# A change to a kernel

A Trainium2 kernel in raw Bass for eight cores. Each change is traced through the code before it is run; then its result is given, and at the end why.

## The inputs

From the reference program:

~~~python
D_MODEL = 1024
BATCH = 8
SEQ = 4096
DEPTH = 2
HEAD_DIM = 64
N_HEADS_A = 6
N_HEADS_C = 6
WIDTH_A = N_HEADS_A * HEAD_DIM
WIDTH_C = N_HEADS_C * HEAD_DIM
WIDTH_B = D_MODEL - WIDTH_A - WIDTH_C
POOL_WINDOWS = (2, 4, 8, 16)
N_POOL_GROUPS = len(POOL_WINDOWS)
POOL_GROUP_DIM = WIDTH_B // N_POOL_GROUPS
DILATED_CONFIGS = ((128, 1), (512, 4), (2048, 16))
GRID_W = 64
NA_ROWS_MAX = 8
NA_COLS = 16
D_FF = -(-(8 * D_MODEL) // (3 * 256)) * 256
PROJ_WIDTH = 3 * WIDTH_A + WIDTH_B + 3 * WIDTH_C
EPS = 1e-6
NEG = -1e30
def setup_inputs(seed: int = 0) -> dict:
    key = jax.random.key(seed)
    ks = jax.random.split(key, 16)
    f32 = jnp.float32
    nrm = lambda k, shape, sc: jax.random.normal(k, shape, f32) * sc
    return {
        "x": nrm(ks[0], (BATCH, SEQ, D_MODEL), 1.0),
        "c": nrm(ks[1], (BATCH, D_MODEL), 1.0),
        "w_ada": nrm(ks[2], (DEPTH, D_MODEL, 6 * D_MODEL), D_MODEL ** -0.5),
        "b_ada": nrm(ks[3], (DEPTH, 6 * D_MODEL), 0.02),
        "norm_mix": 1.0 + nrm(ks[4], (DEPTH, D_MODEL), 0.05),
        "w_in": nrm(ks[5], (DEPTH, D_MODEL, PROJ_WIDTH), D_MODEL ** -0.5),
        "norm_a_out": 1.0 + nrm(ks[6], (DEPTH, WIDTH_A), 0.05),
        "norm_c_out": 1.0 + nrm(ks[7], (DEPTH, WIDTH_C), 0.05),
        "w_pool": nrm(ks[8], (DEPTH, N_POOL_GROUPS, POOL_GROUP_DIM, POOL_GROUP_DIM), POOL_GROUP_DIM ** -0.5),
        "pool_scale": 1.0 + nrm(ks[9], (DEPTH, WIDTH_B), 0.1),
        "rpb": nrm(ks[10], (DEPTH, N_HEADS_C, 2 * NA_ROWS_MAX - 1, 2 * NA_COLS - 1), 0.1),
        "w_out": nrm(ks[11], (DEPTH, D_MODEL, D_MODEL), D_MODEL ** -0.5),
        "norm_ffn": 1.0 + nrm(ks[12], (DEPTH, D_MODEL), 0.05),
        "w_ffn_in": nrm(ks[13], (DEPTH, D_MODEL, 2 * D_FF), D_MODEL ** -0.5),
        "w_ffn_out": nrm(ks[14], (DEPTH, D_FF, D_MODEL), D_FF ** -0.5),
        "norm_final": 1.0 + nrm(ks[15], (D_MODEL,), 0.05),
    }
~~~

## The kernel

This version passes the check below. Parts that the changes do not touch are left out, as marked.

~~~python
import numpy as np
import concourse.bass as bass
import concourse.mybir as mybir
from concourse.bass_utils import run_bass_kernel_spmd
F32 = mybir.dt.float32
BF16 = mybir.dt.bfloat16
AF = mybir.ActivationFunctionType
ALU = mybir.AluOpType
S_ = 4096
D_ = 1024
DFF = 2816
NJ = DFF // 128
PW = 2560
EPS = 1e-6
NEGB = -30000.0
NCOL = 8 + 2 * 8
QK_COLS = (0, 128, 256, 384, 512, 640, 1408, 1536, 1664, 1792, 1920, 2048)
Q_SCALE = (0.125, 0.125, 0.125, 1.0, 1.0, 1.0, 0.125, 0.125, 0.125, 1.0, 1.0, 1.0)
def host_constants():
    j = np.arange(128)[:, None]
    c = np.arange(256)[None, :]
    rel = (c - 64) - j
# ... lines 23 to 48 left out
DIL = (1, 4, 16)
N_SEG = 53
SEG_BASE = (0, 17, 37)
def a_groups():
    return [(bi, d, c, g) for bi, d in enumerate(DIL) for c in range(d) for g in range((S_ // d) // 256)]
def block_span(d, b):
    n = S_ // d
    q0 = max(0, b * 128 - 64)
    q1 = min(n, b * 128 + 192)
    return q0, q1, q0 - (b * 128 - 64)
def seg_span(d, sg):
    if d == 16:
        return 0, 256
    return max(0, 256 * sg - 64), min(S_ // d, 256 * sg + 192)
def seg_index(bi, d, c, sg):
    return SEG_BASE[bi] + c * (1, 5, 1)[bi] + sg
# ... lines 65 to 78 left out
def closed_segments(d, g):
    if d == 16:
        return [0]
    return [g, g + 1] if g == S_ // d // 256 - 1 else [g]
def seg_done_wait(n):
    return (True, n + 1) if n < 17 else (False, n - 16)
# ... lines 85 to 121 left out
def pool_pieces(tt):
    out = []
    for b in range(max(0, 4 * tt - 1), min(32, 4 * tt + 5)):
        qa = max(128 * b - 8, 512 * tt)
        qb = min(128 * b + 136, 512 * tt + 512)
        out.append((b, qa - 512 * tt, qb - 512 * tt, qa - (128 * b - 8)))
    return out
def build_nc():
    nc = bass.Bass("TRN2", target_bir_lowering=False, dynamic_dma_scratch_size=2048)
    dt_in = lambda n, s, d=F32: nc.dram_tensor(n, s, d, kind="ExternalInput").ap()
# ... lines 132 to 146 left out
    y_out = nc.dram_tensor("y", [S_, D_], F32, kind="ExternalOutput").ap()
    dscr = lambda n, s, d: nc.dram_tensor(n, s, d, kind="Internal").ap()
    qk_scr = dscr("qk_scr", [12, 128, S_], BF16)
    v_scr = dscr("v_scr", [2, S_, 576], BF16)
    den_scr = dscr("den_scr", [2, 2, S_], F32)
    rec_scr = dscr("rec_scr", [2, 2, S_], F32)
    xs1 = dscr("xs1", [S_, D_], F32)
    wi_scr = dscr("wi_scr", [2, D_, 2 * DFF], BF16)
    win_scr = dscr("win_scr", [D_, PW], BF16)
    wo_scr = dscr("wo_scr", [2, DFF, D_], BF16)
    ada_scr = dscr("ada_scr", [6, D_], F32)
    mix_scr = dscr("mix_scr", [8, 128, S_], BF16)
    place = [(nc.sbuf_base + 63) // 64 * 64]
    def sb(name, shape, dt):
        n = 2 if dt == BF16 else 4
        for s in shape[1:]:
            n *= s
        t = nc.alloc_sbuf_tensor_at(name, shape, dt, offset=place[0])
        place[0] += (n + 63) // 64 * 64
        return t
    psall = nc.alloc_psum_tensor("psall", [128, 8 * 512], F32)
# ... lines 168 to 190 left out
    wst = sb("wst", [128, D_], F32)
    hf = sb("hf", [128, D_], F32)
    hb = [sb("hb%d" % i, [128, D_], BF16) for i in range(2)]
    band = sb("band_sb", [128, 3, 4, 144], F32)
    wpf = sb("wpf", [128, 2, 128], F32)
    wpb = sb("wpb", [128, 2, 128], BF16)
    xts = [sb("xt%d" % i, [128, 4, D_], F32) for i in range(2)]
    hTs = [sb("hT%d" % i, [128, 8, 512], BF16) for i in range(2)]
    qst = [sb("qst%d" % i, [128, 512], BF16) for i in range(4)]
    vst = [sb("vst%d" % i, [128, 4, 9, 64], BF16) for i in range(2)]
    utok = [sb("utok%d" % i, [128, 4, 256], F32) for i in range(3)]
    pd = [sb("pd%d" % i, [128, 512], BF16) for i in range(2)]
    pst = [sb("pst%d" % i, [128, 512], BF16) for i in range(2)]
    place[0] = stage0
    QT = [sb("QT%d" % i, [128, S_], BF16) for i in range(2)]
    KT = [sb("KT%d" % i, [128, S_], BF16) for i in range(2)]
    Vd = [sb("Vd%d" % i, [128, 32, 192], BF16) for i in range(3)]
    BA = sb("BA", [128, 3, 6, 512], BF16)
    EC = sb("EC", [128, 6, 23 * 64], BF16)
    ET = [sb("ET%d" % i, [128, 2, 512], BF16) for i in range(3)]
    PT = [sb("PT%d" % i, [128, 2, 512], BF16) for i in range(3)]
    mixst = sb("mixst", [128, S_], BF16)
    Rc = sb("Rc", [128, 64], F32)
    acc0 = sb("acc0", [128, 2, S_], F32)
    at_acc1 = place[0]
    acc = [acc0, sb("acc1", [128, 2, S_], F32)]
    place[0] = at_acc1
    rpst = [sb("rpst%d" % i, [128, 23 * 64], F32) for i in range(2)]
    cmk = sb("cmk", [128, 23 * 64], BF16)
    place[0] = stage0
    xt3s = [sb("xt3_%d" % i, [128, 4, D_], F32) for i in range(2)]
    mxs = [sb("mx%d" % i, [128, 8, 512], BF16) for i in range(2)]
    h2f = sb("h2f", [128, D_], F32)
    fot = [sb("fot%d" % i, [128, 512], F32) for i in range(2)]
    adaw3 = [sb("adaw3_%d" % i, [128, 512], F32) for i in range(2)]
    at_nfb = place[0]
    nfb = sb("nfb_sb", [128, D_], F32)
    place[0] = at_nfb
    adac3 = sb("adac3", [128, D_], F32)
    h2 = sb("h2", [128, 4, D_], BF16)
    hT3 = sb("hT3", [128, 8, 512], BF16)
    actb = sb("actb", [128, NJ, 512], BF16)
    wis = [sb("wis%d" % i, [128, 2, 8, 512], BF16) for i in range(2)]
    wosb = sb("wosb", [128, NJ, D_], BF16)
    sil = [sb("sil%d" % i, [128, 512], F32) for i in range(2)]
    osq = [sb("osq%d" % i, [128, 3, 512], BF16) for i in range(2)]
    ssqf = sb("ssqf", [128, 4], F32)
    rsf = sb("rsf", [128, 4], F32)
    rsm = sb("rsm", [128, 8], F32)
    sem = nc.alloc_semaphore
    s_stage = sem("stage_done")
    s_const = sem("const_pool")
# ... lines 243 to 268 left out
    s_qk, s_av = [sem("qk_in%d" % i) for i in range(2)], [sem("v_in%d" % i) for i in range(3)]
    s_sc, s_ex, s_pt, s_pv = sem("score_pe"), sem("exp_act"), sem("p_dve"), sem("pv_pe")
    s_sgA, s_sgD = sem("seg_act"), sem("seg_dve")
    s_cD, s_cO = sem("c_den_act"), sem("c_out_dve")
    s_den, s_rc, s_rec, s_ro, s_rb = sem("den_out"), sem("den_in"), sem("recip_dve"), sem("rec_out"), sem("rec_in")
    s_nrm, s_mxo = sem("norm_dve"), sem("mix_out")
    s_x3 = [[sem("x3_in%d_%d" % (i, s)) for s in range(4)] for i in range(2)]
    s_x3o = [[sem("x3_out%d_%d" % (i, s)) for s in range(4)] for i in range(2)]
# ... lines 277 to 288 left out
    AG, CG = a_groups(), c_groups()
    NA, NC = len(AG), len(CG)
    NG = 3 * NA + 3 * NC
    PAIR_BASE = [p * NA for p in range(3)] + [3 * NA + p * NC for p in range(4)]
    MIX_ROW = (0, 1, 2, 5, 6, 7)
    NP1 = 22 + 7 * 26 + 4
    def pair_of(i):
        p = i // NA if i < 3 * NA else 3 + (i - 3 * NA) // NC
        return p, i - PAIR_BASE[p]
    def tile_base(tt):
        return 0 if tt == 0 else 22 + 26 * (tt - 1)
    def v_base(tt):
        return tile_base(tt) + (14 if tt == 0 else 16)
    PROJ_AT = {4 + 2 * q: q for q in range(8)}
    SQ_AT = {4 * s + 7: s for s in range(4)}
    ADA0 = (G1, SC2, SH2, G2)
    ADA1 = (SC1, SH1, G1, SC2, SH2, G2)
    def quad_done(n):
        t, q = divmod(n, 6)
        return t * 22 + min(22, 4 * (q + 1))
    def proj_bank(tt, q):
        return 0 if tt == 0 and q % 2 == 1 else 4
    def sync_engine():
        e = nc.sync
        n_stage = 0
        def stage_end():
            nonlocal n_stage
            n_stage += 1
            e.drain().then_inc(s_stage, 1)
            e.wait_ge(s_stage, 5 * n_stage)
        e.dma_start(out=cols[:, :], in_=colpack).then_inc(s_cols, 16)
        n_aqk, n_cqk = 0, 0
        for l in range(2):
            x_src = x_in if l == 0 else xs1
            e.dma_start(out=wpf[:, :, :], in_=w_pool[l]).then_inc(s_wp, 16)
            def load_x(tt):
                if tt >= 2:
                    e.wait_ge(s_h, 4 * (l * 8 + tt - 1))
                e.dma_start(out=xts[tt % 2][:, :, :], in_=x_src[tt * 512:(tt + 1) * 512, :].rearrange("(s p) d -> p s d", p=128)).then_inc(s_x[tt % 2], 16)
# ... lines 328 to 340 left out
            else:
                load_x(0)
                e.dma_start(out=A1b[:, :], in_=ada_scr[0:1, :].broadcast_to([128, D_])).then_inc(s_a1in, 16)
                e.dma_start(out=sh1b[:, :], in_=ada_scr[1:2, :].broadcast_to([128, D_])).then_inc(s_a1in, 16)
                e.dma_start(out=nmb[0][:, :], in_=norms[1, 0]).then_inc(s_nm[0], 16)
                e.wait_ge(s_winc, 16 * 8)
# ... lines 347 to 351 left out
            if l == 1:
                for v, dst in ((2, g1b), (3, A2b), (4, sh2b), (5, g2b)):
                    e.dma_start(out=dst[:, :], in_=ada_scr[v:v + 1, :].broadcast_to([128, D_])).then_inc(s_a2in, 16)
            def load_wout(k):
                n = l * 8 + k
                if n > 0:
                    e.wait_ge(s_wout, n)
                e.dma_start(out=wst[:, :], in_=w_out[l, k * 128:(k + 1) * 128, :]).then_inc(s_wst, 16)
            def evicted(g):
                if g % 2 == 0:
                    e.wait_ge(s_evD, g // 2 + 1)
                else:
                    e.wait_ge(s_evA, (g + 1) // 2)
            def store_pool(tt, g):
                for ch in range(2):
                    evicted(l * NP1 + g + ch)
                    e.dma_start(out=mix_scr[3 + ch, :, tt * 512:(tt + 1) * 512], in_=pst[ch][:, :]).then_inc(s_pst[ch], 16)
# ... lines 369 to 387 left out
            for i in range(2):
                e.wait_ge(s_vst[i], 16 * 8 * (l + 1))
                e.wait_ge(s_pst[i], 16 * 8 * (l + 1))
            stage_end()
            def load_qk(p):
                qi, ki = (p, 3 + p) if p < 3 else (3 + p, 6 + p)
                if p >= 2:
                    e.wait_ge(s_sc, l * NG + PAIR_BASE[p - 1])
                e.dma_start(out=QT[p % 2][:, :], in_=qk_scr[qi]).then_inc(s_qk[p % 2], 16)
                e.dma_start(out=KT[p % 2][:, :], in_=qk_scr[ki]).then_inc(s_qk[p % 2], 16)
            def load_v(p, bi):
                d = DIL[bi]
                src = v_scr[0][:, p * 192:(p + 1) * 192].rearrange("(jb q r) f -> q r jb f", r=d, q=128)
                for r in range(d):
                    e.dma_start(out=Vd[bi][:, r * (32 // d):(r + 1) * (32 // d), :], in_=src[:, r, :, :]).then_inc(s_av[bi], 16)
            def load_vc(p):
                e.dma_start(out=Vd[p][:, :, :], in_=v_scr[1][:, p * 192:(p + 1) * 192].rearrange("(t q) f -> q t f", q=128)).then_inc(s_av[p], 16)
            def bounce(p):
                P = l * 6 + p
                sl = p % 2
                if p < 3:
                    e.wait_ge(s_sgA, 17 * (l * 3 + p + 1))
                    e.wait_ge(s_sgD, 36 * (l * 3 + p + 1))
                else:
                    e.wait_ge(s_cD, 8 * (l * 3 + p - 2))
                    e.wait_ge(s_cO, 8 * (l * 3 + p - 2))
                for h in range(2):
                    e.dma_start(out=den_scr[sl, h:h + 1, :].rearrange("h (a b) -> h a b", a=16),
                                in_=acc[sl][64 - 64 * h:65 - 64 * h, h, :].rearrange("p (a b) -> p a b", a=16)).then_inc(s_den, 16)
                e.wait_ge(s_den, 32 * (P + 1))
                e.dma_start(out=Rc[:, :], in_=den_scr[sl].rearrange("h (s w) -> (h s) w", w=64)).then_inc(s_rc, 16)
                e.wait_ge(s_rec, P + 1)
                e.dma_start(out=rec_scr[sl].rearrange("h (s w) -> (h s) w", w=64), in_=Rc[:, :]).then_inc(s_ro, 16)
                e.wait_ge(s_ro, 16 * (P + 1))
                for h in range(2):
                    e.dma_start(out=acc[sl][64 * h:64 * h + 64, 1 - h, :], in_=rec_scr[sl, h:h + 1, :].broadcast_to([64, S_])).then_inc(s_rb, 16)
            def store_mix(p):
                P = l * 6 + p
                for c in range(4):
                    e.wait_ge(s_nrm, 4 * P + c + 1)
                    e.dma_start(out=mix_scr[MIX_ROW[p], :, c * 1024:(c + 1) * 1024], in_=mixst[:, c * 1024:(c + 1) * 1024]).then_inc(s_mxo, 16)
            load_qk(0)
            load_v(0, 0)
            e.wait_ge(s_av[0], 16 * (l * 4 + 1))
            load_v(0, 1)
# ... lines 433 to 438 left out
            for p in range(6):
                if p > 0:
                    bounce(p - 1)
                    if p + 1 < 6:
                        load_qk(p + 1)
                if p < 3:
                    for bi in range(3):
                        e.wait_ge(s_pv, l * NG + PAIR_BASE[p] + 16 * (bi + 1))
                        if p < 2:
                            load_v(p + 1, bi)
                        else:
                            load_vc(bi)
                        if bi == 1 and p > 0:
                            store_mix(p - 1)
                else:
                    store_mix(p - 1)
            bounce(5)
            store_mix(5)
            e.wait_ge(s_mxo, 16 * 24 * (l + 1))
            stage_end()
            def load_quad(n):
                N = l * 48 + n
                if N >= 2:
                    e.wait_ge(s_fi, quad_done(N - 2))
                q = n % 6
                w = 512 if q < 5 else 256
                for gi in range(2):
                    e.dma_start(out=wis[N % 2][:, gi, :, 0:w], in_=wi_scr[l][:, gi * DFF + q * 512:gi * DFF + q * 512 + w].rearrange("(k p) c -> p k c", p=128)).then_inc(s_wi[N % 2], 16)
            def load_mix(tt):
                t = l * 8 + tt
                if t >= 2:
                    e.wait_ge(s_op, 8 * (t - 1))
                    e.wait_ge(s_osq, 2 * (t - 1))
                e.dma_start(out=mxs[t % 2][:, :, :], in_=mix_scr[:, :, tt * 512:(tt + 1) * 512].rearrange("k p n -> p k n")).then_inc(s_mx[t % 2], 16)
            def load_x3(tt):
                t = l * 8 + tt
                for s in range(4):
                    if t >= 2:
                        e.wait_ge(s_x3o[t % 2][s], 16 * (t // 2))
                    e.dma_start(out=xt3s[t % 2][:, s, :], in_=x_src[tt * 512 + s * 128:tt * 512 + (s + 1) * 128, :]).then_inc(s_x3[t % 2][s], 16)
            load_mix(0)
            load_x3(0)
            e.wait_ge(s_wic, 16 * 8 * (l + 1))
            load_quad(0)
            load_quad(1)
            e.wait_ge(s_woc, 16 * 4 * (l + 1))
            for part in range(2):
                e.dma_start(out=wosb[:, part * 11:(part + 1) * 11, :],
                            in_=wo_scr[l, part * 1408:(part + 1) * 1408, :].rearrange("(j p) n -> p j n", p=128)).then_inc(s_wo, 16)
            load_mix(1)
            load_x3(1)
            if l == 1:
                e.dma_start(out=nfb[:, :], in_=nfb_in).then_inc(s_nfb, 16)
            for tt in range(8):
                for q in range(2, 6):
                    load_quad(tt * 6 + q)
                if tt + 2 < 8:
                    load_mix(tt + 2)
                if tt + 1 < 8:
                    load_quad(tt * 6 + 6)
                    load_quad(tt * 6 + 7)
                if tt + 2 < 8:
                    load_x3(tt + 2)
            for i in range(2):
                for s in range(4):
                    e.wait_ge(s_x3o[i][s], 16 * 4 * (l + 1))
            stage_end()
    def tensor_engine():
        e = nc.tensor
        n_stage = 0
        def stage_end():
            nonlocal n_stage
            n_stage += 1
            e.drain().then_inc(s_stage, 1)
            e.wait_ge(s_stage, 5 * n_stage)
        e.wait_ge(s_const, 5)
        pt1 = pb[0].bitcast(BF16)
        for l in range(2):
# ... lines 517 to 521 left out
            def spread(v, hv):
                e.wait_ge(s_ap, 8 * (v + 1))
                if 2 * v + hv > 0:
                    e.wait_ge(s_ad, 2 * v + hv)
                e.matmul(pb[1], lhsT=onesf[:, :], rhs=adac[v % 2][:, hv * 512:(hv + 1) * 512], start=True, stop=True).then_inc(s_am, 1)
            def turn(tt, s):
                n = (l * 8 + tt) * 4 + s
                e.wait_ge(s_h, n + 1)
                if n > 0:
                    e.wait_ge(s_hT, n)
                for c in range(8):
                    mm = e.transpose(out=pt1[:, c * 128:(c + 1) * 128], in_=hb[n % 2][:, c * 128:(c + 1) * 128], identity=identb[:, :])
                mm.then_inc(s_tr, 1)
            def bank_free(g):
                if g >= 6:
                    G = l * NP1 + g - 6
                    if g % 2 == 0:
                        e.wait_ge(s_evD, G // 2 + 1)
                    else:
                        e.wait_ge(s_evA, (G + 1) // 2)
            def pooled(tt, g):
                G = l * NP1 + tile_base(min(tt + 1, 7))
# ... lines 544 to 557 left out
            def pool_linear(g):
                for ch in range(2):
                    bank_free(g + ch)
                    G = l * NP1 + g - 2 + ch if g == tile_base(8) + 2 else l * NP1 + g - 10 + ch
                    if ch == 0:
                        e.wait_ge(s_wpb, l + 1)
                        e.wait_ge(s_evD, G // 2 + 1)
                    else:
                        e.wait_ge(s_evA, (G + 1) // 2)
                    e.matmul(pb[2 + (g + ch) % 6], lhsT=wpb[:, ch, :], rhs=pd[ch][:, :], start=True, stop=True).then_inc(s_p1, 1)
# ... lines 568 to 613 left out
            def scores(i):
                p, gi = pair_of(i)
                T = l * NG + i
# ... lines 617 to 621 left out
                Q, K = QT[p % 2], KT[p % 2]
# ... lines 623 to 640 left out
            def values(i):
                p, gi = pair_of(i)
                T = l * NG + i
                e.wait_ge(s_pt, T + 1)
                if p < 3:
# ... lines 646 to 648 left out
                    for bb in range(2):
                        b = 2 * g + bb
                        for sg, qa, qb, opens, closes in block_pieces(d, b):
                            n = seg_index(bi, d, c, sg)
                            N = p * N_SEG + n
# ... lines 654 to 663 left out
                else:
# ... lines 665 to 673 left out
                    if opens and n >= 2:
                        e.wait_ge(s_cD, l * 24 + n - 1)
                        e.wait_ge(s_cO, l * 24 + n - 1)
                    bo, bd = pb[4 + 2 * (n % 2)], pb[5 + 2 * (n % 2)]
                    for bx, (m, off, runs) in enumerate(blocks):
# ... lines 679 to 681 left out
                        for hh, bank in enumerate((bo, bd)):
                            mm = e.matmul(bank[:, o:o + nr * 64], lhsT=Vd[pc][:, m, hh * 64:hh * 64 + 128],
                                          rhs=PT[i % 3][:, hh, off:off + nr * 64], start=first, stop=last, skip_group_check=True)
                mm.then_inc(s_pv, 1)
            scores(0)
            scores(1)
# ... lines 688 to 694 left out
            def row_sums(tt, mi):
                t = l * 8 + tt
                e.wait_ge(s_osq, 2 * t + mi + 1)
                if mi == 0 and tt > 0:
                    e.wait_ge(s_xo, 24 * t)
                if mi == 0 and l == 0 and tt >= 3:
                    e.wait_ge(s_ad3, 2 * min(6, tt - 2))
                for s in range(4):
                    for c in range(3):
                        mm = e.matmul(pb[6][:, (mi * 4 + s) * 2:(mi * 4 + s) * 2 + 2], lhsT=osq[mi][:, c, s * 128:(s + 1) * 128],
                                      rhs=onesb[:, 0:2], start=(c == 0), stop=(c == 2), skip_group_check=True)
                mm.then_inc(s_oss, 1)
            def proj(tt, q):
                t = l * 8 + tt
                s, nh = divmod(q, 2)
                G = t * 8 + q
                b = proj_bank(tt, q)
                if q == 0:
                    e.wait_ge(s_wout, 8 * (l + 1))
                    e.wait_ge(s_mx[t % 2], 16 * (t // 2 + 1))
                    if tt > 0:
                        e.wait_ge(s_fad, 8 * (t - 1))
                if tt > 0 and q > 0:
                    e.wait_ge(s_xo, 3 * G)
                if tt == 0 and q >= 2:
                    e.wait_ge(s_xo, 3 * (G - 1))
                for pq, ks in ((0, (0, 1, 2)), (1, (3, 4)), (2, (5, 6, 7))):
                    if q == 0 and pq == 2:
                        e.wait_ge(s_rm1, t + 1)
                    for k in ks:
                        mm = e.matmul(pb[b + pq], lhsT=mxs[t % 2][:, k, s * 128:(s + 1) * 128],
                                      rhs=wout_sb[:, k, nh * 512:(nh + 1) * 512], start=(k == ks[0]), stop=(k == ks[-1]))
                mm.then_inc(s_op, 1)
            def turn(tt, s):
                t = l * 8 + tt
                e.wait_ge(s_h2, 4 * t + s + 1)
                if 4 * t + s > 0:
                    e.wait_ge(s_hT3, 4 * t + s)
                for c in range(8):
                    mm = e.transpose(out=ptr[:, c * 128:(c + 1) * 128], in_=h2[:, s, c * 128:(c + 1) * 128], identity=identb[:, :])
                mm.then_inc(s_tr3, 1)
            def ffn_in(tt, j):
                t = l * 8 + tt
                n = t * 22 + j
                N = t * 6 + j // 4
                if j % 4 == 0:
                    e.wait_ge(s_wi[N % 2], 32 * (N // 2 + 1))
                if j == 0:
                    e.wait_ge(s_hT3, 4 * (t + 1))
                    e.wait_ge(s_xo, 24 * (t + 1))
                if n >= 2:
                    e.wait_ge(s_sil, n - 1)
                    e.wait_ge(s_act, n - 1)
                for gi in range(2):
                    for k in range(8):
                        mm = e.matmul(pb[(j % 2) * 2 + gi], lhsT=wis[N % 2][:, gi, k, (j % 4) * 128:(j % 4) * 128 + 128], rhs=hT3[:, k, :], start=(k == 0), stop=(k == 7))
                mm.then_inc(s_fi, 1)
            def ffn_out(tt, g):
# ... lines 753 to 765 left out
            def spread3(v, hv):
                e.wait_ge(s_ap3, 16 * (v + 1))
                if 2 * v + hv > 0:
                    e.wait_ge(s_ad3, 2 * v + hv)
                e.matmul(pb[6], lhsT=onesf[:, :], rhs=adac3[:, hv * 512:(hv + 1) * 512], start=True, stop=True).then_inc(s_am3, 1)
            row_sums(0, 0)
            row_sums(0, 1)
            for q in range(8):
                proj(0, q)
            for s in range(4):
                turn(0, s)
            for tt in range(8):
                for j in range(NJ):
                    ffn_in(tt, j)
                    if tt + 1 < 8:
                        if j == 1:
                            row_sums(tt + 1, 0)
                        if j == 2:
                            row_sums(tt + 1, 1)
                        if j in PROJ_AT:
                            proj(tt + 1, PROJ_AT[j])
                for g in range(8):
                    ffn_out(tt, g)
                    if tt + 1 < 8 and 1 <= g <= 4:
                        turn(tt + 1, g - 1)
                    if l == 0 and 1 <= tt <= 6 and g in (2, 4):
                        spread3(tt - 1, g // 2 - 1)
            stage_end()
    def scalar_engine():
        e = nc.scalar
        n_stage = 0
        def stage_end():
            nonlocal n_stage
            n_stage += 1
            e.drain().then_inc(s_stage, 1)
            e.wait_ge(s_stage, 5 * n_stage)
        e.wait_ge(s_cols, 16)
        e.activation(out=cact[:, :], in_=cols[:, 0:8], func=AF.Silu).then_inc(s_cact, 1)
        for l in range(2):
            cb = 8 + 8 * l
            def squares(tt, s):
                n = (l * 8 + tt) * 4 + s
                if s == 0:
                    e.wait_ge(s_x[tt % 2], 16 * (l * 4 + tt // 2 + 1))
                    if n > 0:
                        e.wait_ge(s_ms, l * 8 + tt)
                if n > 0:
                    e.wait_ge(s_sq, n)
                e.activation(out=junk[:, :], in_=xts[tt % 2][:, s, :], func=AF.Square, accum_out=ssq[:, s:s + 1]).then_inc(s_sq, 1)
            def root(tt):
                e.wait_ge(s_ms, l * 8 + tt + 1)
                e.activation(out=rs[:, :], in_=rs[:, :], func=AF.Sqrt).then_inc(s_rt, 1)
            def to_hT(tt, s):
                n = (l * 8 + tt) * 4 + s
                e.wait_ge(s_tr, n + 1)
                if tt >= 2 and s == 0:
                    e.wait_ge(s_p1, l * NP1 + tile_base(tt - 1))
                e.copy(out=hTs[tt % 2][:, :, s * 128:(s + 1) * 128], in_=pb[0].bitcast(BF16).rearrange("p (c n) -> p c n", c=8)).then_inc(s_hT, 1)
            def pool_evict(tt, gp, gl):
                G = l * NP1
                n = l * 8 + tt
                if gp is not None:
                    e.wait_ge(s_p1, G + gp + 2)
                    e.activation(out=pd[1][:, :], in_=pb[2 + (gp + 1) % 6], func=AF.Copy).then_inc(s_evA, 1)
                if gl is not None:
                    e.wait_ge(s_p1, G + gl + 2)
                    if n > 0:
                        e.wait_ge(s_pst[1], 16 * n)
                    e.activation(out=pst[1][:, :], in_=pb[2 + (gl + 1) % 6], func=AF.Copy, scale=cols[:, cb + 4:cb + 5]).then_inc(s_evA, 1)
# ... lines 835 to 839 left out
            for tt in range(8):
                t = l * 8 + tt
                g = tile_base(tt)
                G = l * NP1
# ... lines 844 to 871 left out
            def exps(i):
                p, gi = pair_of(i)
                T = l * NG + i
# ... lines 875 to 886 left out
            def evict(i):
                p, gi = pair_of(i)
                T = l * NG + i
                if p < 3:
                    bi, d, c, g = AG[gi]
                    if bi == 0:
                        e.wait_ge(s_pv, T + 1)
                        if g == 0 and p >= 2:
                            e.wait_ge(s_nrm, 4 * (l * 6 + p - 1))
                        if g == 0 and p == 1:
                            e.wait_ge(s_ecx, 6 * (l + 1))
                        for sg in closed_segments(d, g):
                            N = p * N_SEG + sg
                            q0, q1 = seg_span(d, sg)
                            bank = pb[4 + N % 3].rearrange("p (a q) -> p a q", a=2)
                            e.copy(out=acc[p % 2][:, :, q0:q1], in_=bank[:, :, 0:q1 - q0]).then_inc(s_sgA, 1)
                else:
                    t, _, _, _, closes = CG[gi]
                    if closes:
                        n = (p - 3) * 8 + t
                        e.wait_ge(s_pv, T + 1)
                        if t == 0:
                            e.wait_ge(s_nrm, 4 * (l * 6 + p - 1))
                        e.copy(out=acc[p % 2][:, 1, t * 512:(t + 1) * 512], in_=pb[5 + 2 * (n % 2)]).then_inc(s_cD, 1)
            def table(h):
                e.wait_ge(s_rp[h % 2], 16 * (l * 3 + h // 2 + 1))
                e.activation(out=EC[:, h, :], in_=rpst[h % 2][:, :], func=AF.Exp).then_inc(s_ecx, 1)
# ... lines 914 to 923 left out
            def mix_squares(tt, mi):
                t = l * 8 + tt
                e.wait_ge(s_mx[t % 2], 16 * (t // 2 + 1))
                if t > 0:
                    e.wait_ge(s_oss, 2 * t - 1 + mi)
                e.activation(out=osq[mi][:, :, :], in_=mxs[t % 2][:, 5 * mi:5 * mi + 3, :], func=AF.Square).then_inc(s_osq, 1)
            def mix_root(tt):
                t = l * 8 + tt
                e.wait_ge(s_rm1, t + 1)
                e.activation(out=rsm[:, :], in_=rsm[:, :], func=AF.Sqrt).then_inc(s_rm2, 1)
            def x_squares(tt, s):
                t = l * 8 + tt
                e.wait_ge(s_xo, 24 * t + 6 * (s + 1))
                if t > 0 and s == 0:
                    e.wait_ge(s_ms3, t)
                if 4 * t + s > 0:
                    e.wait_ge(s_sq3, 4 * t + s)
                e.activation(out=junk[:, :], in_=xt3s[t % 2][:, s, :], func=AF.Square, accum_out=ssq[:, s:s + 1]).then_inc(s_sq3, 1)
            def x_root(tt):
                t = l * 8 + tt
                e.wait_ge(s_ms3, t + 1)
                e.activation(out=rs[:, :], in_=rs[:, :], func=AF.Sqrt).then_inc(s_rt3, 1)
            def to_hT3(tt, s):
                t = l * 8 + tt
                e.wait_ge(s_tr3, 4 * t + s + 1)
                if t > 0:
                    e.wait_ge(s_fi, 22 * t)
                e.copy(out=hT3[:, :, s * 128:(s + 1) * 128], in_=pb[7].bitcast(BF16).rearrange("p (c n) -> p c n", c=8)).then_inc(s_hT3, 1)
            def silu(tt, j):
                J = (l * 8 + tt) * 22 + j
                e.wait_ge(s_fi, J + 1)
                if J >= 2:
                    e.wait_ge(s_act, J - 1)
                e.activation(out=sil[J % 2][:, :], in_=pb[(j % 2) * 2], func=AF.Silu).then_inc(s_sil, 1)
            def finish_row(tt, s):
# ... lines 959 to 961 left out
                if l == 1:
# ... lines 963 to 966 left out
                    if n >= 4:
                        e.wait_ge(s_msf, n - 3)
                    e.activation(out=junk[:, :], in_=xt3s[t % 2][:, s, :], func=AF.Square, accum_out=ssqf[:, s:s + 1]).then_inc(s_sqf, 1)
                    e.wait_ge(s_msf, n + 1)
                    e.activation(out=rsf[:, s:s + 1], in_=rsf[:, s:s + 1], func=AF.Sqrt).then_inc(s_rtf, 1)
                    e.wait_ge(s_y, n + 1)
                e.dma_start(out=x_dst[tt * 512 + s * 128:tt * 512 + (s + 1) * 128, :], in_=xt3s[t % 2][:, s, :]).then_inc(s_x3o[t % 2][s], 16)
            mix_squares(0, 0)
            mix_squares(0, 1)
# ... lines 976 to 1004 left out
    def vector_engine():
        e = nc.vector
        n_stage = 0
        def stage_end():
            nonlocal n_stage
            n_stage += 1
            e.drain().then_inc(s_stage, 1)
            e.wait_ge(s_stage, 5 * n_stage)
        e.wait_ge(s_cols, 16)
        e.wait_ge(s_cact, 1)
        for l in range(2):
# ... lines 1016 to 1041 left out
            def vector_half(v, hv):
                what = ADA0[v]
                hs = slice(hv * 512, (hv + 1) * 512)
                e.wait_ge(s_am, 2 * v + hv + 1)
                if what == SC2:
                    e.wait_ge(s_nm[1], 16)
                    e.scalar_tensor_tensor(out=A2b[:, hs], in0=pb[1], scalar=1.0, in1=nmb[1][:, hs], op0=ALU.add, op1=ALU.mult).then_inc(s_ad, 1)
                else:
                    dst = {G1: g1b, SH2: sh2b, G2: g2b}[what]
                    e.tensor_copy(out=dst[:, hs], in_=pb[1]).then_inc(s_ad, 1)
            def out_weight(k):
                n = l * 8 + k
                e.wait_ge(s_wst, 16 * (n + 1))
                if k == 0 and l == 0:
                    e.wait_ge(s_ad, 2)
                if k in (3, 4):
                    e.tensor_tensor(out=wout_sb[:, k, :], in0=wst[:, :], in1=g1b[:, :], op=ALU.mult).then_inc(s_wout, 1)
                else:
                    e.scalar_tensor_tensor(out=wout_sb[:, k, :], in0=wst[:, :], scalar=cols[:, cb + k:cb + k + 1], in1=g1b[:, :],
                                           op0=ALU.mult, op1=ALU.mult).then_inc(s_wout, 1)
            def mean(tt):
                t = l * 8 + tt
                e.wait_ge(s_sq, 4 * (t + 1))
                e.tensor_scalar(out=rs[:, :], in0=ssq[:, :], scalar1=1.0 / D_, scalar2=EPS, op0=ALU.mult, op1=ALU.add).then_inc(s_ms, 1)
            def h_row(tt, s):
                t = l * 8 + tt
                n = 4 * t + s
                if s == 0:
                    e.wait_ge(s_rt, t + 1)
                    e.reciprocal(out=rs[:, :], in_=rs[:, :]).then_inc(s_rs, 1)
                    e.wait_ge(s_rs, t + 1)
                if n > 0:
                    e.wait_ge(s_h, n)
                e.scalar_tensor_tensor(out=hf[:, :], in0=xts[tt % 2][:, s, :], scalar=rs[:, s:s + 1], in1=A1b[:, :], op0=ALU.mult, op1=ALU.mult).then_inc(s_hf, 1)
                e.wait_ge(s_hf, n + 1)
                if n >= 2:
                    e.wait_ge(s_tr, n - 1)
                e.tensor_tensor(out=hb[n % 2][:, :], in0=hf[:, :], in1=sh1b[:, :], op=ALU.add).then_inc(s_h, 1)
            def pool_evict(tt, gp, gl):
                G = l * NP1
                n = l * 8 + tt
                if gp is not None:
                    e.wait_ge(s_p1, G + gp + 1)
                    e.tensor_scalar(out=pd[0][:, :], in0=pb[2 + gp % 6], scalar1=1.0, scalar2=None, op0=ALU.mult).then_inc(s_evD, 1)
                if gl is not None:
                    e.wait_ge(s_p1, G + gl + 1)
                    if n > 0:
                        e.wait_ge(s_pst[0], 16 * n)
                    e.tensor_scalar(out=pst[0][:, :], in0=pb[2 + gl % 6], scalar1=cols[:, cb + 3:cb + 4], scalar2=None, op0=ALU.mult).then_inc(s_evD, 1)
# ... lines 1091 to 1093 left out
            for tt in range(8):
                t = l * 8 + tt
                g = tile_base(tt)
                G = l * NP1
# ... lines 1098 to 1131 left out
            pool_evict(7, tile_base(8), tile_base(8) + 2)
            stage_end()
            def weigh(i):
                p, gi = pair_of(i)
                T = l * NG + i
                e.wait_ge(s_ex, T + 1)
                if T >= 3:
                    e.wait_ge(s_pv, T - 2)
                E, W = ET[i % 3], PT[i % 3]
                if p < 3:
# ... lines 1142 to 1158 left out
            def evict(i):
                p, gi = pair_of(i)
                T = l * NG + i
                if p < 3:
                    bi, d, c, g = AG[gi]
                    if bi > 0:
                        e.wait_ge(s_pv, T + 1)
                        if gi == 16:
                            e.wait_ge(s_sgA, 17 * (l * 3 + p + 1))
                        if gi == 32:
                            e.wait_ge(s_sgD, 36 * (l * 3 + p) + 20)
                        for sg in closed_segments(d, g):
                            n = seg_index(bi, d, c, sg)
                            q0, q1 = seg_span(d, sg)
                            bank = pb[4 + (p * N_SEG + n) % 3].rearrange("p (a q) -> p a q", a=2)
                            dst = acc[p % 2][:, :, c + d * q0:c + d * (q1 - 1) + 1:d]
                            e.tensor_tensor(out=dst, in0=bank[:, :, 0:q1 - q0], in1=dst, op=ALU.add).then_inc(s_sgD, 1)
                else:
                    t, _, _, _, closes = CG[gi]
                    if closes:
                        n = (p - 3) * 8 + t
                        e.wait_ge(s_pv, T + 1)
                        e.tensor_scalar(out=acc[p % 2][:, 0, t * 512:(t + 1) * 512], in0=pb[4 + 2 * (n % 2)], scalar1=1.0, scalar2=None, op0=ALU.mult).then_inc(s_cO, 1)
            def invert(p):
                P = l * 6 + p
                e.wait_ge(s_rc, 16 * (P + 1))
                e.reciprocal(out=Rc[:, :], in_=Rc[:, :]).then_inc(s_rec, 1)
            def normalise(p, c):
                P = l * 6 + p
                if c == 0:
                    e.wait_ge(s_rb, 32 * (P + 1))
                    if p >= 3:
                        e.wait_ge(s_cO, 8 * (l * 3 + p - 2))
                    if P > 0:
                        e.wait_ge(s_mxo, 16 * 4 * P)
                ts = slice(c * 1024, (c + 1) * 1024)
                e.tensor_tensor(out=mixst[:, ts], in0=acc[p % 2][:, 0, ts], in1=acc[p % 2][:, 1, ts], op=ALU.mult).then_inc(s_nrm, 1)
            def table(h):
                e.wait_ge(s_ecx, l * 6 + h + 1)
                if h == 0:
                    e.wait_ge(s_cm, 16 * (l + 1))
                e.tensor_tensor(out=EC[:, h, :], in0=EC[:, h, :], in1=cmk[:, :], op=ALU.mult).then_inc(s_ec, 1)
            weigh(0)
            weigh(1)
            for i in range(2, NG):
                p, gi = pair_of(i)
                weigh(i)
                evict(i - 2)
                if 22 <= i < 46 and i % 4 == 2:
                    table((i - 22) // 4)
                if p > 0 and gi == 14:
                    invert(p - 1)
                if p > 0 and gi in (27, 30, 33, 36):
                    normalise(p - 1, (gi - 27) // 3)
            evict(NG - 2)
            evict(NG - 1)
            invert(5)
            for c in range(4):
                normalise(5, c)
            stage_end()
            def mix_rstd(tt):
                t = l * 8 + tt
                e.wait_ge(s_oss, 2 * (t + 1))
                e.tensor_scalar(out=rsm[:, :], in0=pb[6][:, 0:16].rearrange("p (a q) -> p a q", q=2)[:, :, 0], scalar1=1.0 / 384.0, scalar2=EPS,
                                op0=ALU.mult, op1=ALU.add).then_inc(s_rm1, 1)
            def proj(tt, q):
                t = l * 8 + tt
                xt = xt3s[t % 2]
                if q == 0:
                    e.wait_ge(s_rm2, t + 1)
                    e.reciprocal(out=rsm[:, :], in_=rsm[:, :]).then_inc(s_rm3, 1)
                    e.wait_ge(s_rm3, t + 1)
                s, nh = divmod(q, 2)
                if nh == 0:
                    e.wait_ge(s_x3[t % 2][s], 16 * (t // 2 + 1))
                G = t * 8 + q
                b = proj_bank(tt, q)
                xs = xt[:, s, nh * 512:(nh + 1) * 512]
                e.wait_ge(s_op, G + 1)
                e.scalar_tensor_tensor(out=xs, in0=pb[b], scalar=rsm[:, s:s + 1], in1=xs, op0=ALU.mult, op1=ALU.add).then_inc(s_xo, 1)
                e.wait_ge(s_xo, 3 * G + 1)
                e.tensor_tensor(out=xs, in0=pb[b + 1], in1=xs, op=ALU.add).then_inc(s_xo, 1)
                e.wait_ge(s_xo, 3 * G + 2)
                e.scalar_tensor_tensor(out=xs, in0=pb[b + 2], scalar=rsm[:, 4 + s:5 + s], in1=xs, op0=ALU.mult, op1=ALU.add).then_inc(s_xo, 1)
            def x_mean(tt):
                t = l * 8 + tt
                e.wait_ge(s_sq3, 4 * (t + 1))
                e.tensor_scalar(out=rs[:, :], in0=ssq[:, :], scalar1=1.0 / D_, scalar2=EPS, op0=ALU.mult, op1=ALU.add).then_inc(s_ms3, 1)
            def h2_row(tt, s):
                t = l * 8 + tt
                n = 4 * t + s
                if s == 0:
                    e.wait_ge(s_rt3, t + 1)
                    e.reciprocal(out=rs[:, :], in_=rs[:, :]).then_inc(s_rs3, 1)
                    e.wait_ge(s_rs3, t + 1)
                if n >= 1:
                    e.wait_ge(s_h2, n)
                e.scalar_tensor_tensor(out=h2f[:, :], in0=xt3s[t % 2][:, s, :], scalar=rs[:, s:s + 1], in1=A2b[:, :], op0=ALU.mult, op1=ALU.mult).then_inc(s_h2f, 1)
                e.wait_ge(s_h2f, n + 1)
                if t > 0:
                    e.wait_ge(s_tr3, n - 3)
                e.tensor_tensor(out=h2[:, s, :], in0=h2f[:, :], in1=sh2b[:, :], op=ALU.add).then_inc(s_h2, 1)
            def gated(tt, j):
                J = (l * 8 + tt) * 22 + j
                e.wait_ge(s_sil, J + 1)
                if j == 0 and tt > 0:
                    e.wait_ge(s_fo, 8 * (l * 8 + tt))
                e.tensor_tensor(out=actb[:, j, :], in0=pb[(j % 2) * 2 + 1], in1=sil[J % 2][:, :], op=ALU.mult).then_inc(s_act, 1)
            def ffn_add(tt, g):
                t = l * 8 + tt
                s, nh = divmod(g, 2)
                xs = xt3s[t % 2][:, s, nh * 512:(nh + 1) * 512]
                n = 8 * t + g
                e.wait_ge(s_fo, n + 1)
                if n >= 2:
                    e.wait_ge(s_fad, n - 1)
                e.tensor_tensor(out=fot[n % 2][:, :], in0=pb[4 + g % 2], in1=g2b[:, nh * 512:(nh + 1) * 512], op=ALU.mult).then_inc(s_fog, 1)
                e.wait_ge(s_fog, n + 1)
                e.tensor_tensor(out=xs, in0=fot[n % 2][:, :], in1=xs, op=ALU.add).then_inc(s_fad, 1)
            def last_norm(tt, s):
                n = tt * 4 + s
                xt = xt3s[tt % 2]
                e.wait_ge(s_sqf, n + 1)
                e.tensor_scalar(out=rsf[:, s:s + 1], in0=ssqf[:, s:s + 1], scalar1=1.0 / D_, scalar2=EPS, op0=ALU.mult, op1=ALU.add).then_inc(s_msf, 1)
                e.wait_ge(s_rtf, n + 1)
                e.reciprocal(out=rsf[:, s:s + 1], in_=rsf[:, s:s + 1]).then_inc(s_rsf, 1)
                e.wait_ge(s_rsf, n + 1)
                e.scalar_tensor_tensor(out=xt[:, s, :], in0=xt[:, s, :], scalar=rsf[:, s:s + 1], in1=nfb[:, :], op0=ALU.mult, op1=ALU.mult).then_inc(s_y, 1)
# ... lines 1287 to 1312 left out
    def gpsimd_engine():
        e = nc.gpsimd
        n_stage = 0
        def stage_end():
            nonlocal n_stage
            n_stage += 1
            e.drain().then_inc(s_stage, 1)
            e.wait_ge(s_stage, 5 * n_stage)
# ... lines 1321 to 1333 left out
            def load_ada(n):
                v, k = divmod(n, 8)
                what = ADA0[v]
                if n >= 3:
                    e.wait_ge(s_ap, n - 2)
                e.dma_start(out=adaw[n % 3][:, :], in_=w_ada[0, k * 128:(k + 1) * 128, what * D_:(what + 1) * D_]).then_inc(s_aw[n % 3], 16)
# ... lines 1340 to 1374 left out
                def load_ada3(n):
                    v, kh = divmod(n, 16)
                    k, hv = divmod(kh, 2)
                    c0 = ADA1[v] * D_ + hv * 512
                    if n >= 2:
                        e.wait_ge(s_ap3, n - 1)
                    e.dma_start(out=adaw3[n % 2][:, :], in_=w_ada[1, k * 128:(k + 1) * 128, c0:c0 + 512]).then_inc(s_aw3[n % 2], 16)
# ... lines 1382 to 1421 left out
_CONST = None
def _prep_inputs(x, c, w_ada, b_ada, norm_mix, w_in, norm_a_out, norm_c_out, w_pool, pool_scale, rpb, w_out,
                 norm_ffn, w_ffn_in, w_ffn_out, norm_final):
    global _CONST
    if _CONST is None:
        _CONST = host_constants()
# ... lines 1428 to 1459 left out
def kernel(**inputs):
    in_maps = _prep_inputs(**inputs)
    nc = build_nc()
    res = run_bass_kernel_spmd(nc, in_maps, core_ids=list(range(8)))
    return np.stack([np.asarray(res.results[b]["y"], dtype=np.float32) for b in range(8)], axis=0)
~~~

## The check

Each version is built for the chip and then run in the instruction-level simulator with its race detector on. The run must end, and the outputs must be finite and agree with the reference within bounds. A version can fail by a data race, a semaphore race, a deadlock, NaN or inf, wrong values, a read of memory that it has not written, or a refusal by the build. The simulator fills memory that was never written with NaN and refuses most reads of bytes that still belong to an earlier tile. The race detector takes semaphore waits and drains, with what follows from them, as order. Queue order serves between TensorE's matmuls and transposes, except in the row-tile case below; on another engine it does not order a compute instruction's write after an earlier compute instruction's read, whatever the distance. It also counts as data races, when nothing orders them, two engines on one PSUM bank and 32-partition quadrant, reads included; two matmuls from different row tiles of one tiling mode into one bank and quadrant; and two Pool instructions in which different Q7 cores both read or both write the same 16 partitions, the cores being counted from each operand's start partition. A wait on an engine's compute instruction covers its earlier compute instructions. Most reads of SBUF or PSUM bytes last written under another tensor's name are refused, padding included.

## Change 1, to the kernel above

~~~diff
--- before.py
+++ after.py
@@ -202,10 +202,11 @@
     pd = [sb("pd%d" % i, [128, 512], BF16) for i in range(2)]
     pst = [sb("pst%d" % i, [128, 512], BF16) for i in range(2)]
     place[0] = stage0
-    QT = [sb("QT%d" % i, [128, S_], BF16) for i in range(2)]
-    KT = [sb("KT%d" % i, [128, S_], BF16) for i in range(2)]
-    Vd = [sb("Vd%d" % i, [128, 32, 192], BF16) for i in range(3)]
+    QT0, KT0 = sb("QT0", [128, S_], BF16), sb("KT0", [128, S_], BF16)
+    Vd = [sb("Vd%d" % i, [128, 32, 192], BF16) for i in range(2)]
     BA = sb("BA", [128, 3, 6, 512], BF16)
+    QT, KT = [QT0, sb("QT1", [128, S_], BF16)], [KT0, sb("KT1", [128, S_], BF16)]
+    Vd = Vd + [sb("Vd2", [128, 32, 192], BF16)]
     EC = sb("EC", [128, 6, 23 * 64], BF16)
     ET = [sb("ET%d" % i, [128, 2, 512], BF16) for i in range(3)]
     PT = [sb("PT%d" % i, [128, 2, 512], BF16) for i in range(3)]
@@ -218,7 +219,9 @@
     rpst = [sb("rpst%d" % i, [128, 23 * 64], F32) for i in range(2)]
     cmk = sb("cmk", [128, 23 * 64], BF16)
     place[0] = stage0
-    xt3s = [sb("xt3_%d" % i, [128, 4, D_], F32) for i in range(2)]
+    xt3_0 = sb("xt3_0", [128, 4, D_], F32)
+    wis = [sb("wis%d" % i, [128, 2, 8, 512], BF16) for i in range(2)]
+    xt3s = [xt3_0, sb("xt3_1", [128, 4, D_], F32)]
     mxs = [sb("mx%d" % i, [128, 8, 512], BF16) for i in range(2)]
     h2f = sb("h2f", [128, D_], F32)
     fot = [sb("fot%d" % i, [128, 512], F32) for i in range(2)]
@@ -230,7 +233,6 @@
     h2 = sb("h2", [128, 4, D_], BF16)
     hT3 = sb("hT3", [128, 8, 512], BF16)
     actb = sb("actb", [128, NJ, 512], BF16)
-    wis = [sb("wis%d" % i, [128, 2, 8, 512], BF16) for i in range(2)]
     wosb = sb("wosb", [128, NJ, D_], BF16)
     sil = [sb("sil%d" % i, [128, 512], F32) for i in range(2)]
     osq = [sb("osq%d" % i, [128, 3, 512], BF16) for i in range(2)]
@@ -402,25 +404,31 @@
                     e.dma_start(out=Vd[bi][:, r * (32 // d):(r + 1) * (32 // d), :], in_=src[:, r, :, :]).then_inc(s_av[bi], 16)
             def load_vc(p):
                 e.dma_start(out=Vd[p][:, :, :], in_=v_scr[1][:, p * 192:(p + 1) * 192].rearrange("(t q) f -> q t f", q=128)).then_inc(s_av[p], 16)
-            def bounce(p):
-                P = l * 6 + p
+            def bounce(p, hf=0):
+                B = l * 7 + p + hf
                 sl = p % 2
+                w = 64 if p < 5 else 32
+                ws = slice(w * hf, w * hf + w)
+                q = slice(0, S_) if p < 5 else slice(hf * S_ // 2, (hf + 1) * S_ // 2)
                 if p < 3:
                     e.wait_ge(s_sgA, 17 * (l * 3 + p + 1))
                     e.wait_ge(s_sgD, 36 * (l * 3 + p + 1))
                 else:
-                    e.wait_ge(s_cD, 8 * (l * 3 + p - 2))
-                    e.wait_ge(s_cO, 8 * (l * 3 + p - 2))
+                    done = 8 * (l * 3 + p - 2) - (4 if p == 5 and hf == 0 else 0)
+                    e.wait_ge(s_cD, done)
+                    e.wait_ge(s_cO, done)
                 for h in range(2):
-                    e.dma_start(out=den_scr[sl, h:h + 1, :].rearrange("h (a b) -> h a b", a=16),
-                                in_=acc[sl][64 - 64 * h:65 - 64 * h, h, :].rearrange("p (a b) -> p a b", a=16)).then_inc(s_den, 16)
-                e.wait_ge(s_den, 32 * (P + 1))
-                e.dma_start(out=Rc[:, :], in_=den_scr[sl].rearrange("h (s w) -> (h s) w", w=64)).then_inc(s_rc, 16)
-                e.wait_ge(s_rec, P + 1)
-                e.dma_start(out=rec_scr[sl].rearrange("h (s w) -> (h s) w", w=64), in_=Rc[:, :]).then_inc(s_ro, 16)
-                e.wait_ge(s_ro, 16 * (P + 1))
+                    e.dma_start(out=den_scr[sl, h:h + 1, q].rearrange("h (a b) -> h a b", a=16),
+                                in_=acc[sl][64 - 64 * h:65 - 64 * h, h, q].rearrange("p (a b) -> p a b", a=16)).then_inc(s_den, 16)
+                e.wait_ge(s_den, 32 * (B + 1))
                 for h in range(2):
-                    e.dma_start(out=acc[sl][64 * h:64 * h + 64, 1 - h, :], in_=rec_scr[sl, h:h + 1, :].broadcast_to([64, S_])).then_inc(s_rb, 16)
+                    e.dma_start(out=Rc[64 * h:64 * h + 64, ws], in_=den_scr[sl, h, q].rearrange("(s w) -> s w", w=w)).then_inc(s_rc, 16)
+                e.wait_ge(s_rec, B + 1)
+                for h in range(2):
+                    e.dma_start(out=rec_scr[sl, h, q].rearrange("(s w) -> s w", w=w), in_=Rc[64 * h:64 * h + 64, ws]).then_inc(s_ro, 16)
+                e.wait_ge(s_ro, 32 * (B + 1))
+                for h in range(2):
+                    e.dma_start(out=acc[sl][64 * h:64 * h + 64, 1 - h, q], in_=rec_scr[sl, h:h + 1, q].broadcast_to([64, S_ if p < 5 else S_ // 2])).then_inc(s_rb, 16)
             def store_mix(p):
                 P = l * 6 + p
                 for c in range(4):
@@ -450,12 +458,8 @@
                             load_vc(bi)
                         if bi == 1 and p > 0:
                             store_mix(p - 1)
-                else:
+                elif p < 5:
                     store_mix(p - 1)
-            bounce(5)
-            store_mix(5)
-            e.wait_ge(s_mxo, 16 * 24 * (l + 1))
-            stage_end()
             def load_quad(n):
                 N = l * 48 + n
                 if N >= 2:
@@ -476,17 +480,24 @@
                     if t >= 2:
                         e.wait_ge(s_x3o[t % 2][s], 16 * (t // 2))
                     e.dma_start(out=xt3s[t % 2][:, s, :], in_=x_src[tt * 512 + s * 128:tt * 512 + (s + 1) * 128, :]).then_inc(s_x3[t % 2][s], 16)
-            load_mix(0)
+            e.wait_ge(s_pv, l * NG + PAIR_BASE[5])
             load_x3(0)
             e.wait_ge(s_wic, 16 * 8 * (l + 1))
             load_quad(0)
             load_quad(1)
+            store_mix(4)
+            bounce(5, 0)
+            bounce(5, 1)
+            store_mix(5)
+            e.wait_ge(s_mxo, 16 * 24 * (l + 1))
+            stage_end()
+            load_mix(0)
+            load_mix(1)
+            load_x3(1)
             e.wait_ge(s_woc, 16 * 4 * (l + 1))
             for part in range(2):
                 e.dma_start(out=wosb[:, part * 11:(part + 1) * 11, :],
                             in_=wo_scr[l, part * 1408:(part + 1) * 1408, :].rearrange("(j p) n -> p j n", p=128)).then_inc(s_wo, 16)
-            load_mix(1)
-            load_x3(1)
             if l == 1:
                 e.dma_start(out=nfb[:, :], in_=nfb_in).then_inc(s_nfb, 16)
             for tt in range(8):
@@ -778,9 +789,9 @@
                 for j in range(NJ):
                     ffn_in(tt, j)
                     if tt + 1 < 8:
-                        if j == 1:
+                        if j == 2:
                             row_sums(tt + 1, 0)
-                        if j == 2:
+                        if j == 3:
                             row_sums(tt + 1, 1)
                         if j in PROJ_AT:
                             proj(tt + 1, PROJ_AT[j])
@@ -1179,18 +1190,19 @@
                         n = (p - 3) * 8 + t
                         e.wait_ge(s_pv, T + 1)
                         e.tensor_scalar(out=acc[p % 2][:, 0, t * 512:(t + 1) * 512], in0=pb[4 + 2 * (n % 2)], scalar1=1.0, scalar2=None, op0=ALU.mult).then_inc(s_cO, 1)
-            def invert(p):
-                P = l * 6 + p
-                e.wait_ge(s_rc, 16 * (P + 1))
-                e.reciprocal(out=Rc[:, :], in_=Rc[:, :]).then_inc(s_rec, 1)
+            def invert(p, hf=0):
+                B = l * 7 + p + hf
+                ws = slice(0, 64) if p < 5 else slice(32 * hf, 32 * hf + 32)
+                e.wait_ge(s_rc, 32 * (B + 1))
+                e.reciprocal(out=Rc[:, ws], in_=Rc[:, ws]).then_inc(s_rec, 1)
             def normalise(p, c):
                 P = l * 6 + p
-                if c == 0:
-                    e.wait_ge(s_rb, 32 * (P + 1))
+                if c == 0 or p == 5 and c == 2:
+                    e.wait_ge(s_rb, 32 * (l * 7 + p + c // 2 + 1))
                     if p >= 3:
-                        e.wait_ge(s_cO, 8 * (l * 3 + p - 2))
-                    if P > 0:
-                        e.wait_ge(s_mxo, 16 * 4 * P)
+                        e.wait_ge(s_cO, 8 * (l * 3 + p - 2) - (4 if p == 5 and c == 0 else 0))
+                if c == 0 and P > 0:
+                    e.wait_ge(s_mxo, 16 * 4 * P)
                 ts = slice(c * 1024, (c + 1) * 1024)
                 e.tensor_tensor(out=mixst[:, ts], in0=acc[p % 2][:, 0, ts], in1=acc[p % 2][:, 1, ts], op=ALU.mult).then_inc(s_nrm, 1)
             def table(h):
@@ -1208,13 +1220,17 @@
                     table((i - 22) // 4)
                 if p > 0 and gi == 14:
                     invert(p - 1)
+                if p == 5 and gi == NC - 10:
+                    invert(5, 0)
                 if p > 0 and gi in (27, 30, 33, 36):
                     normalise(p - 1, (gi - 27) // 3)
             evict(NG - 2)
             evict(NG - 1)
-            invert(5)
-            for c in range(4):
-                normalise(5, c)
+            normalise(5, 0)
+            normalise(5, 1)
+            invert(5, 1)
+            normalise(5, 2)
+            normalise(5, 3)
             stage_end()
             def mix_rstd(tt):
                 t = l * 8 + tt
~~~

### Trace

1. Hunks in the diff's order.
 - Stage-2 SBUF: order becomes QT0, KT0, Vd0, Vd1, BA, QT1, KT1, Vd2, EC.
 - Stage-3 SBUF: order becomes xt3_0, wis0, wis1, xt3_1, mxs and so on; the old `wis` line is removed.
 - `bounce(p, hf)`: counter B, column halves for p = 5, two DMAs each on s_rc and s_ro.
 - Sync loop: `store_mix(4)` leaves the loop. The wait on s_pv, `load_x3(0)` and quads 0 and 1 precede `store_mix(4)`, `bounce(5, 0)`, `bounce(5, 1)`, `store_mix(5)` and `stage_end`. mix(1) and x3(1) move before wosb.
 - TensorE: `row_sums` moves from j = 1, 2 to j = 2, 3.
 - Vector: `invert(p, hf)`, `normalise` waits, `invert(5, 0)` at `gi == NC - 10`, and a new tail.

2. SBUF offsets from stage0, in bytes. QT0 is 0–8192, KT0 to 16384, Vd0 to 28672, Vd1 to 40960, BA to 59392, QT1 to 67584, KT1 to 75776, Vd2 to 88064. Stage 3 has xt3_0 at 0–16384, wis0 to 32768, wis1 to 49152. Both totals are unchanged, being permutations of 64-byte multiples.

3. Do the early loads hit anything that pair 5 uses? They cover QT0, KT0, Vd0, Vd1 and the first 8192 bytes of BA. Pair 5 uses `QT[p % 2]`, which is slot 1, and `load_vc(2)` fills Vd2 for it. The wait `s_pv >= l * NG + PAIR_BASE[5]` follows every PV matmul of pairs 0 to 4. Each such matmul waited on s_pt, so the weighing of A pairs precedes it too. The BA read itself is in unprinted lines of `weigh`. On the printed lines the overlap is ordered.

4. Waits inside the early loads. For l = 1, `load_x3(0)` has t = 8 and needs s_x3o at 64, reached when layer 0 ended. `load_quad(0)` has N = 48 and needs s_fi at quad_done(46) = 7 * 22 + 20 = 174; layer 0 leaves 176. The s_wic producer is in unprinted gpsimd lines. No printed line makes a cycle here.

5. Counts in `bounce`. B runs 0..4 for p < 5, then 5 and 6; layer 1 starts at 7. s_den, s_rc, s_ro and s_rb each gain 32 per bounce, and the waits use 32 * (B + 1). s_rec gains 1 per `invert`. For p = 5, half 0 uses Rc columns 0–31 and queries 0–2047; half 1 uses 32–63 and 2048–4095. For each head, a half of Rc holds 64 partitions by 32 = 2048 values, which matches.

6. Can the increments of the second half meet the first half's s_rb wait? The s_rb DMAs of `bounce(5, 1)` follow s_rec = B + 1 from `invert(5, 1)`. Vector issues that after `normalise(5, 0)`, which waited 32 * (l * 7 + 6). They cannot meet it.

7. Is the first half complete when bounced? `done` is 8 * (3l + 3) - 4 = 24l + 20, so tiles 0..3 of pair 5 are evicted: queries 0–2047. Later evictions touch columns from 2048 on. The ranges are disjoint.

8. Does `invert(5, 0)` close a cycle with sync? The chain is as follows.
 - Vector at p = 5, gi = NC - 10: `e.wait_ge(s_rc, 32 * (B + 1))` with B = 7l + 5.
 - Those s_rc DMAs are in `bounce(5, 0)`, issued by sync after `store_mix(4)`.
 - `store_mix(4)` waits `s_nrm, 4 * P + c + 1` for c = 0..3, so it needs `normalise(4, 3)`.
 - Vector issues `normalise(4, 3)` at p = 5, gi = 36, and in the loop body the `invert(5, 0)` test stands before the normalise test.
 So Vector must pass gi = 36 before it reaches NC - 10. That requires NC - 10 > 36, hence NC >= 47. At NC = 46 or less the wait precedes the normalise it depends on.

9. How large is NC? `c_groups` is unprinted, but the printed shapes constrain it. A tile is 512 queries, 8 grid rows of 64; a key block is 128 keys, 2 grid rows (`Vd[pc][:, m, ...]`, 32 blocks). A group carries several blocks at `off` in a 512-column PT, so up to 8 rows. With an 8-row window an interior tile meets 8 blocks, of 2, 4, 6, 8, 7, 5, 3, 1 query rows, 36 in all. The 23 columns of EC agree: 9 offsets for unclipped rows and 14 for clipped ones.

10. Packing that. In sequence: [2,4], [6], [8], [7], [5,3], [1] gives 6 groups. Best fit gives 5: [8], [7,1], [6,2], [5,3], [4]. The top tile has 6, 8, 8, 8, 3, 1: 5 groups. The bottom tile has 2, 4, 8, 8, 7, 5: 5 groups. Thus NC is 6 * 6 + 10 = 46 with sequential packing and 40 with tight packing. Only unpacked blocks would give more (60), and the `off` field speaks against that. The old code needs NC >= 37 for gi = 36, which both satisfy.

11. Running NC = 40: `invert(5, 0)` falls at gi = 30, after normalise(4, 0) and (4, 1 not yet, since 30 comes later in the same body). Sync stores chunk 0 and then waits for chunk 1 for ever; Vector waits for s_rc for ever. With NC = 46 the invert is at gi = 36, textually before `normalise(4, 3)`: sync waits on chunk 3, and the same cycle closes. This is met in layer 0, before any stage-3 work.

12. `row_sums` at j = 3: the matmul follows `ffn_in(3)`, which needs s_act for j = 1. Vector's `mix_rstd` position is in unprinted lines. If it stood before gated(1), a second cycle would exist; this cannot be settled. `proj` at j = 4 still follows both sums on TensorE.

13. Operands of the new DMAs: partition ranges 0–63 and 64–127 through dim 0, with matching element counts. The waits use full multiples of 16, as the Trainium skill's DMA page requires. No fault here.

14. Weighing. Memory order and semaphore counts hold on the printed lines. The cycle of steps 8 to 11 depends on NC being at most 46, which the printed shapes strongly suggest though the function is unseen. If it holds, it is certain on every schedule and precedes anything else. The forecast is a deadlock in layer 0 at pair 5, with Vector on s_rc and sync on s_nrm.

Verdict before the run: it deadlocks (chance of passing: 24 in 100).

### Result

The version deadlocked.

~~~text
DeadlockException: Deadlock detected!
simulate(): machine quiescent with 5 timeline(s) still parked — deadlock:
  Core 0: DVE waits for SP, SP waits for DVE.
  Core 0: DVE is stuck at I-30331 (EventSemaphore, just before kernel.py:1197): den_in (Sem187) is 160 and must be >= 192. SP I-722 (DMACopy, kernel.py:425) would add 16, but comes 11 instructions after I-711, where SP is stuck; 17 more instructions would add to it.
  Core 0: SP is stuck at I-711 (EventSemaphore, just before kernel.py:436): norm_dve (Sem191) is 17 and must be >= 18. DVE I-30333 (TensorTensor, kernel.py:1207) would add 1, but comes 2 instructions after I-30331, where DVE is stuck; 30 more instructions would add to it.
  Core 0: PE is stuck at I-6905 (EventSemaphore, just before kernel.py:694): p_dve (Sem180) is 255 and must be >= 256. DVE I-30337 (TensorTensor, kernel.py:1166) would add 1, but comes 6 instructions after I-30331, where DVE is stuck; 272 more instructions would add to it.
  Core 0: ACT is stuck at I-25192 (EventSemaphore, just before kernel.py:897): score_pe (Sem178) is 258 and must be >= 259. PE I-6912 (Matmult, kernel.py:649) would add 1, but comes 7 instructions after I-6905, where PE is stuck; 269 more instructions would add to it.
  Core 0: PL is stuck at I-35236 (EventSemaphore, just before kernel.py:1397): stage_done (Sem100) is 6 and must be >= 10. ACT I-25214 (Drain, just before kernel.py:940) would add 1, but comes 22 instructions after I-25192, where ACT is stuck; 23 more instructions would add to it.
~~~

## Trying a fix

Steps 8 to 11 found this cycle. `den_in` 160 of 192 is `invert(5, 0)` with B = 5; `norm_dve` 17 of 18 is `store_mix(4)` at chunk 1. `p_dve` 255 equals 144 + 2 * NC + (NC - 10) + 1, so NC is 40 and the stop is at gi = 30, before `normalise(4, 1)`. The inversion must follow `normalise(4, 3)` at gi = 36.

~~~diff
--- before.py
+++ after.py
@@ -1221,5 +1221,5 @@
                 if p > 0 and gi == 14:
                     invert(p - 1)
-                if p == 5 and gi == NC - 10:
+                if p == 5 and gi == NC - 3:
                     invert(5, 0)
                 if p > 0 and gi in (27, 30, 33, 36):
~~~

With NC = 40 the inversion falls at gi = 37, after all four chunks of pair 4, so `store_mix(4)` and `bounce(5, 0)` can be issued while Vector waits; tiles 0 to 3 are evicted by then. Order and counts of B are unchanged. The run had passed the early loads of layer 0 only. What may still show is the unseen place of `mix_rstd` against `row_sums` at j = 3, or an unprinted user of the overlaid bytes. Chance of passing: 77 in 100.

The patched version passed the check.

The run confirms that the inversion at gi = 37 closes no cycle in either layer, and that the hunks kept pass together; none was tested alone, and the patched version was not run on a chip. The patch cures the fault. It gives up part of the overlap: the part of `bounce(5, 0)` after the inversion now has only pair 5's last two trips and the closing evictions beside it. The same test placed below the normalise test, at gi = 36, would also stand after `normalise(4, 3)`; that form was not run.

## Why change 1 failed

An in-order engine must issue, ahead of a wait, every instruction of its own that the awaited increment depends on. The rule comes from the code; the message confirms it. Before the change `invert(5)` stood after the loop, behind all of pair 4's normalises. A chip would hang too (not run): both engines wait on unsatisfiable semaphores, which the Trainium skill's page on debugging hangs lists as a cause.

The trace in hindsight. The forecast was right. Steps 8 and 11 decided it, and step 11's NC = 40 case is the reported one. Its closing words, "before any stage-3 work", are too wide: sync had by then issued `load_x3(0)`, `load_quad(0)` and `load_quad(1)`, which stand before `store_mix(4)`.

Steps 9 and 10 reasoned about the left-out `c_groups` and left 40 or 46 open; the message settles it. Steps 3, 4 and 12 also touched left-out lines. The patched version keeps the early loads and the moved `row_sums` and passes, so the cycle that step 12 could not exclude is absent there.

To carry over. When a change moves an engine's wait earlier in its program, follow the awaited increment back through the other engine's program order, and check that whatever that engine first needs from the waiting engine is issued ahead of the new wait, also within the same trip.
